# A change to a kernel

A Trainium2 kernel in raw Bass. Each change is traced through the code before it is run; then its result is given, and at the end why.

## The inputs

From the reference program:

~~~python
D_MODEL = 2048
BATCH = 1
SEQ = 256
DEPTH = 1
N_MIXERS = 4
MEM_LEN = 256
RMS_EPS = 1e-6
NEG = -1e30
BIG = 1e30
SSD_EXPAND = 2
SSD_D_INNER = SSD_EXPAND * D_MODEL
SSD_HEAD_DIM = 64
SSD_N_HEADS = SSD_D_INNER // SSD_HEAD_DIM
SSD_N_GROUPS = 8
SSD_HPG = SSD_N_HEADS // SSD_N_GROUPS
SSD_D_STATE = 128
SSD_CONV = 4
SSD_CHUNK = 128
SSD_CONV_DIM = SSD_D_INNER + 2 * SSD_N_GROUPS * SSD_D_STATE
SSD_IN_DIM = SSD_D_INNER + SSD_CONV_DIM + SSD_N_HEADS
NSA_HEAD_DIM = 128
NSA_N_HEADS = D_MODEL // NSA_HEAD_DIM
NSA_KV_GROUPS = 4
NSA_HPG = NSA_N_HEADS // NSA_KV_GROUPS
NSA_KV_DIM = NSA_KV_GROUPS * NSA_HEAD_DIM
NSA_CMP_BLOCK = 32
NSA_CMP_STRIDE = 16
NSA_CMP_HIDDEN = 256
NSA_SLC_BLOCK = 64
NSA_TOPK = 16
NSA_N_LOCAL = 2
NSA_WINDOW = 512
NSA_Q_BLOCK = 64
NSA_WIN_Q_BLOCK = 128
NSA_IN_DIM = NSA_N_HEADS * NSA_HEAD_DIM + 6 * NSA_KV_DIM + 3 * NSA_N_HEADS
SGU_CHUNK = 128
SGU_WIDTH = 2 * D_MODEL
SGU_GROUPS = 8
SGU_GROUP_DIM = SGU_WIDTH // SGU_GROUPS
XA_HEADS = 4
def setup_inputs(seed=0):
    out = dict(first_inputs(seed))
    for name, value in second_inputs(seed + 1).items():
        if name != "x":
            out[name + "_2"] = value
    return out
def setup_inputs(seed=0):
    import zlib
    import numpy as np
    out = dict(_drawn_inputs(seed))
    spreads = {}
    factors = {'ffn_conv_b': 3.42,
     'kv_norm_g_2': 8.0,
     'fgate_b_2': 64.0,
     'norm1_g_2': 5.354,
     'norm2_g_2': 8.0,
     'conv_b_2': 8.0,
     'final_g_2': 7.958}
    for name, (base, spread) in spreads.items():
        noise = np.random.default_rng([zlib.crc32(name.encode()), seed]).standard_normal(out[name].shape)
        drawn = base * np.exp(spread * noise) if base else spread * noise
        out[name] = __import__('jax').numpy.asarray(drawn.astype(out[name].dtype))
    for name, factor in factors.items():
        out[name] = (out[name] * factor).astype(out[name].dtype)
    return out
~~~

## The kernel

This version passes the check below. Parts that the changes do not touch are left out, as marked.

~~~python
from contextlib import ExitStack
import numpy as np
import concourse.bass as bass
from concourse import mybir
F32 = mybir.dt.float32
F32R = mybir.dt.float32r
ALU = mybir.AluOpType
ACT = mybir.ActivationFunctionType
AX_X = mybir.AxisListType.X
P = 128
L = 256
TT = L // P
D = 2048
KC = D // P
BLK = 512
# ... lines 16 to 19 left out
GROUPS, HPG, HD, NST = 8, 8, 64, 128
HEADS = GROUPS * HPG
DI = HEADS * HD
XS_COL, B_COL, C_COL, DT_COL = DI, 2 * DI, 2 * DI + GROUPS * NST, 2 * DI + 2 * GROUPS * NST
CONV_CH = (DI + 2 * GROUPS * NST) // P
SSD_TAPS = 4
# ... lines 26 to 28 left out
FC = F // P
FB = F // BLK
FFN_TAPS = 3
# ... lines 32 to 62 left out
U_SSD = 0
BCD = 2 * NST + HEADS
# ... lines 65 to 89 left out
N_X, N_Y, N_P1, N_H1, N_MEM, N_P2, N_H2, N_P3, N_1, N_CKV, N_2, N_FIN = range(12)
TRANSPOSED = [N_X, N_H1, N_MEM, N_H2, N_1, N_2]
BY_TILE = [N_H1, N_H2, N_1, N_2]
BY_GROUP = [N_X, N_MEM]
FIRST_TILE_ORDER = (1, 0, 2, 3)
FIRST_TILE_BANK = (1, 0, 2, 3)
# ... lines 96 to 101 left out
TURNED = [k for k, (_kind, _, _) in enumerate(IN2_UNITS) if _kind not in ("odd", "bv")]
# ... lines 103 to 118 left out
    use, n = {}, [0] * 4
    for name, i, b in order:
        use[name, i] = (b, n[b])
# ... lines 122 to 124 left out
T_PLAN = [("params0", (0, 0, 1, 0)), (N_X, (2,) * 4), ("params", (1, 1, 1, 0)),
# ... lines 126 to 133 left out
class Chain:
    def __init__(self, eng, sem):
        self.eng, self.sem, self.n, self.reg, self.per = eng, sem, 0, None, 0
    def __call__(self, ins):
        self.n += 1
        ins.then_inc(self.sem, 1)
        self.eng.wait_ge(self.sem, self.n if self.reg is None else self.reg * self.per + self.n)
# ... lines 141 to 150 left out
def program(nc, I, out):
    with ExitStack() as ctx:
        def sb(name, shape, dt=F32):
            return ctx.enter_context(nc.sbuf_tensor(name, shape, dt))
        def sem(name):
            return ctx.enter_context(nc.semaphore(name))
        hT = sb("hT", [P, KC, 2, L], F32R)
        hT_hi, hT_lo = hT[:, :, 0, :], hT[:, :, 1, :]
        raw = sb("raw", [P, 4, 4 * BLK])
        w_hi = sb("w_hi", [P, 4, 4 * BLK], F32R)
        w_lo = sb("w_lo", [P, 4, 4 * BLK], F32R)
# ... lines 162 to 257 left out
        PB = [ctx.enter_context(nc.psum_tensor(f"PB{k}", [P, BLK], F32)) for k in range(4)]
# ... lines 259 to 269 left out
        hi_ready, lo_ready = sem("hi_ready"), sem("lo_ready")
        quad_used = sem("quad_used")
        proj_evac = sem("proj_evac")
        tf = [sem(f"t{b}_full") for b in range(4)]
        te = [sem(f"t{b}_empty") for b in range(4)]
        xs_hi, xs_lo = sem("xs_hi"), sem("xs_lo")
        consts_ready, cols_ready = sem("consts_ready"), sem("cols_ready")
        rows0_landed, rows_landed = sem("rows0_landed"), sem("rows_landed")
# ... lines 278 to 283 stand in the diff
        ph_full = [sem(f"ph{b}_full") for b in range(4)]
        ph_empty = [sem(f"ph{b}_empty") for b in range(4)]
        bank_done, bank_squared = sem("bank_done"), sem("bank_squared")
        h_hi_done = sem("h_hi_done")
        exp_asked, exp_done = sem("exp_asked"), sem("exp_done")
        da_ready, acsT_ready, acsT_stored = sem("da_ready"), sem("acsT_ready"), sem("acsT_stored")
        acs_landed, diff_made, diff_ready = sem("acs_landed"), sem("diff_made"), sem("diff_ready")
        decay_ready, m_ready = sem("decay_ready"), sem("m_ready")
# ... lines 292 to 315 left out
        def quad(buf, j, n):
            return buf[:, j, :].rearrange("p (c n) -> p c n", c=4)[:, :, 0:n]
# ... lines 318 to 331 left out
        def col(name, k):
            return cols[:, bass.ds(k + COLS[name][0], 1)]
# ... lines 334 to 337 left out
        def keys(tt, causal=True):
# ... lines 339 to 341 left out
        ragged = [slice(0, P), slice(P, P + L)]
# ... lines 343 to 353 left out
        def h_bank(n, tt, b):
            if tt == 0 and n in BY_TILE:
                at = FIRST_TILE_BANK[b]
                return PB[at], ph_full[at], ph_empty[at], BY_TILE.index(n)
            if n in BY_GROUP:
                at, use = group_at(tt, b)
                return T[at], tf[at], te[at], TB[n][at] + use
            return T[b], tf[b], te[b], TB[n][b] + (tt if n not in BY_TILE else 0)
        def t_idx(n):
            return TRANSPOSED.index(n)
        def split_count(n, tt, b):
            if n in BY_GROUP:
                return 8 * t_idx(n) + 2 * b + tt + 1
            at = FIRST_TILE_ORDER.index(b) if tt == 0 and n in BY_TILE else b
            return 8 * t_idx(n) + 4 * tt + at + 1
# ... lines 369 to 382 left out
        def acc_landed(engine, k, unit, tt, nb):
            if tt == TT - 1 and nb == NB - 1:
                engine.wait_ge(quad_used, 4 * unit)
# ... lines 386 to 393 left out
        DOWN = {"wout": (U_WOUT, X_WOUT, DI // P // 4, bigc), "xo": (U_XO, X_XO, 1, xa_oT),
                "dn1": (U_DN1, X_DN1, FC // 4, bigc), "wo2": (U_WO2, X_WO2, KC // 4, mixT),
                "dn2": (U_DN2, X_DN2, FC // 4, bigc)}
        FFN = {1: (U_UP1, E_UP1, TB["up1"], "ffn_conv_w", "ffn_conv_b"),
# ... lines 398 to 407 left out
        def store_bank(engine, nb):
            s = slice(nb * BLK, (nb + 1) * BLK)
            engine.wait_ge(out_ready, nb)
            engine.dma_start(out[0, P:2 * P, s], tmp_big[:, 1, s]).then_inc(out_stored, 16)
        def gain_bank(engine, nb):
            s = slice(nb * BLK, (nb + 1) * BLK)
# ... lines 414 to 416 left out
        def _(sp):
            def load_up(q, w, c0, n, first=False, js=range(4)):
                for j in js:
                    if not first:
                        sp.wait_ge(lo_ready, q - 3 + j)
                    sp.dma_start(quad(raw, j, n), w[:, 4 * j:4 * j + 4, bass.ds(c0, n)]).then_inc(raw_landed[j], 16)
            def load_halves(q, w, c0):
                for j in range(4):
                    sp.wait_ge(lo_ready, q - 3 + j)
                    sp.dma_start(wide(raw, j), w[:, 8 * (j % 2):8 * (j % 2) + 8, bass.ds(c0 + 2 * NST * (j // 2), 2 * NST)])\
                        .then_inc(raw_landed[j], 16)
            def load_down(name):
                unit, _, n, _ = DOWN[name]
                def rows(q, chunk):
                    for j in range(4):
                        sp.wait_ge(lo_ready, q - 3 + j)
                        sp.dma_start(raw[:, j, :], down_w[name][:, bass.ds(chunk + j, 1), :].rearrange("p c n -> p (c n)"))\
# ... lines 434 to 444 left out
            def load_bcd(j):
                for c0, n, at, landed_at in ((B_COL, NST, 0, raw_landed), (C_COL, NST, NST, c_landed), (DT_COL, HEADS, 2 * NST, dt_landed)):
                    sp.dma_start(quad(raw, j, BCD)[:, :, at:at + n], w_ssd[:, 4 * j:4 * j + 4, c0:c0 + n]).then_inc(landed_at[j], 16)
            def load_x(j, tt, landed_at):
                at = slice(j * BLK, (j + 1) * BLK)
                sp.dma_start(xt[:, tt, at], I["x"][0, tt * P:(tt + 1) * P, at]).then_inc(landed_at, 16)
# ... lines 451 to 457 left out
            load_halves(4 * (U_SSD + 1), w_ssd, XS_COL)
            load_up(4 * (U_SSD + 2), w_ssd, 0, BLK)
            with nc.sync.Fori(2, GROUPS + 1) as g1:
                q = g1 * 12 + (4 * U_SSD - 12)
                for j in range(4):
                    sp.wait_ge(lo_ready, q - 3 + j)
                    for k in range(2):
                        sp.dma_start(quad(raw, j, 2 * NST)[:, :, k * NST:(k + 1) * NST],
# ... lines 466 to 476 left out
            for k, (kind, _, c) in enumerate(IN2_UNITS):
# ... lines 478 to 483 left out
                for j in range(4):
                    sp.wait_ge(lo_ready, 4 * U_ODD - 3 + j)
# ... lines 486 to 497 left out
        def _(pool):
# ... lines 499 to 538 left out
            def exponents(g):
# ... lines 540 to 542 left out
                for c in range(TT):
                    e = ssd_m[:, :, c * P:(c + 1) * P]
                    at_s = acs[:, c, bass.ds(g * HPG, HPG)].unsqueeze(2).broadcast_to([P, HPG, P])
                    ins = nc.gpsimd.tensor_tensor(e, e, at_s, ALU.subtract)
# ... lines 547 to 646 left out
        def _(act):
            def hi(q, land, j, n=4 * BLK, land_sem=None, first=False):
                act.wait_ge(land_sem or raw_landed[j], land)
                if not first:
                    act.wait_ge(quad_used, q - 3 + j)
                dst, src = (w_hi[:, j, :], raw[:, j, :]) if n == 4 * BLK else (quad(w_hi, j, n), quad(raw, j, n))
                nc.scalar.activation(dst, src, ACT.Copy).then_inc(hi_ready, 1)
# ... lines 654 to 656 left out
            def hi_bc(g, j):
                act.wait_ge(c_landed[j], g * 16 + 16)
                hi(g * 12 + 4 * U_SSD, g * 48 + landed(U_SSD), j, 2 * NST)
            def evac(q, pair, dst, norm, n=BLK, func=ACT.Copy, c0=0):
                act.wait_ge(rstd_done, nth(norm, TT - 1))
                act.wait_ge(quad_used, q + 4)
                for tt in range(TT):
                    ins = nc.scalar.activation(dst[:, tt, 0:n], PB[2 * pair + tt][:, c0:c0 + n], func, scale=rstd(norm)[:, tt:tt + 1])
# ... lines 665 to 667 left out
            def h_hi(n, tt, gain, k0, quads=None, banks=range(4)):
                for b in banks:
                    if quads is not None:
                        act.wait_ge(quad_used, quads + b)
                    bank, full, _, uses = h_bank(n, tt, b)
                    act.wait_ge(full, uses + 1)
                    for c in range(4):
                        k = 4 * b + c
                        ins = nc.scalar.activation(hT_hi[:, k, tt * P:(tt + 1) * P], bank[:, c * P:(c + 1) * P], ACT.Copy,
                                                   scale=col(gain, k0 + k))
                    ins.then_inc(h_hi_done, 1)
            def down_first(name, ready, js=range(4)):
                unit, _, _, src = DOWN[name]
                act.wait_ge(quad_used, 4 * unit - 3)
                for j in js:
                    ready(j)
                    nc.scalar.activation(hT_hi[:, j, :], src[:, j, :], ACT.Copy).then_inc(xs_hi, 1)
            def down_rest(name):
                unit, _, n, src = DOWN[name]
                with nc.scalar.Fori(0, n - 1) as i:
                    for j in range(4):
                        hi(i * 4 + 4 * (unit + 1), i * 16 + landed(unit + 1), j)
                        nc.scalar.activation(hT_hi[:, j, :], chunk(src, i * 4 + (4 + j)), ACT.Copy).then_inc(xs_hi, 1)
            def y_round(j, k):
                nc.scalar.activation(as_tokens(hT_hi[:, j, :]), y_tokens(chunk(bigc, k)), ACT.Copy, scale=col("ssd_norm_g", k))\
                    .then_inc(xs_hi, 1)
            def wout_first():
                act.wait_ge(quad_used, 4 * U_WOUT - 3)
# ... lines 696 to 703 left out
            def square_bank(n, tt, nb, src, scratch, each=None):
# ... lines 705 to 708 left out
                elif each is not None:
# ... lines 710 to 718 left out
            def after_down(unit, post, n, k, gain, k0, scratch=xn_big):
                if post is not None:
                    square_sums(post, k, unit, 0)
                hi_unit(unit, js=(0, 1))
                h_hi(n, 0, gain, k0, None, FIRST_TILE_ORDER[0:1])
                hi_unit(unit, js=(2,))
                if post is not None:
                    square_sums(post, k, unit, 1, (0,))
                act.wait_ge(quad_used, 4 * unit - 1)
                h_hi(n, 0, gain, k0, None, FIRST_TILE_ORDER[1:2])
                if post is not None:
                    square_sums(post, k, unit, 1, (1, 2, 3))
                act.wait_ge(quad_used, 4 * unit)
                h_hi(n, 0, gain, k0, None, FIRST_TILE_ORDER[2:3])
                hi_unit(unit, js=(3,))
                h_hi(n, 0, gain, k0, None, FIRST_TILE_ORDER[3:4])
                square_residual(n, k, 0, scratch)
                h_hi(n, 1, gain, k0, None, (0, 1))
                square_residual(n, k, 1, scratch)
                h_hi(n, 1, gain, k0, None, (2, 3))
            def hi_bcd(j):
# ... lines 740 to 758 stand in the diff
                evac(4 * U_SSD, 0, sp_tmp[0].rearrange("p (a h) -> p a h", a=TT), N_X, HEADS, c0=2 * NST)
                evac(4 * U_SSD, 0, u_bc0, N_X, 2 * NST)
            def time_steps_exp():
                act.wait_ge(small_landed, 48)
                nc.scalar.activation(a_log, a_log, ACT.Exp).then_inc(exp_done, 1)
                act.wait_ge(exp_asked, 1)
                nc.scalar.activation(sp_tmp[2], sp_tmp[2], ACT.Exp).then_inc(exp_done, 1)
# ... lines 766 to 768 left out
            def last_y_out():
                act.wait_ge(y_moved, 256 * (GROUPS - 1))
                for b in range(2):
                    act.wait_ge(tf[2 + b], tb[2 + b] + GROUPS + 1)
                    for c in range(2):
                        k = (GROUPS - 1) * 4 + (2 * b + c)
                        ins = nc.scalar.activation(y_tokens(bigc[:, k, :]), as_tokens(T2[2 + b][:, c, :]), ACT.Copy)
                    ins.then_inc(te[2 + b], 1)
            def half_low(q, pair, dst):
                act.wait_ge(quad_used, q)
                for f in range(2):
                    ins = nc.scalar.activation(dst[:, f, :], PB[2 * pair + f][:, L:2 * L], ACT.Copy)
                ins.then_inc(ssd_low, 1)
            def group(g, prev, nxt):
                q = g * 12 + 4 * U_SSD
                land = lambda k: g * 48 + landed(U_SSD + k)
# ... lines 785 to 793 left out
                else:
                    hi(q + 4, land(1), 0)
                    for tt in range(TT):
                        square(N_X, tt, xt[:, tt, :], xn_big[:, tt, :])
# ... lines 798 to 817 left out
                for k in range(2):
                    c = g + (32 + 8 * k)
                    ins = nc.scalar.activation(bc[:, k, :], u_bc[:, k, :] if prev else T2[0][:, k, :], ACT.Identity, bias=col("ssd_conv_b", c),
                                               scale=col("ssd_conv_w", c + (SSD_TAPS - 1) * CONV_CH))
# ... lines 822 to 832 left out
                for k in range(4):
                    c = g * 4 + k
                    ins = nc.scalar.activation(xc[:, k, :], u_xs[:, k, :], ACT.Identity, bias=col("ssd_conv_b", c),
                                               scale=col("ssd_conv_w", c + (SSD_TAPS - 1) * CONV_CH))
# ... lines 837 to 850 left out
                evac(q + 8, 1, zs, N_X, BLK, ACT.Silu)
# ... lines 852 to 858 left out
            after_down(U_XQ, N_P1, N_H1, 1, "norm_pre", KC)
            def hi_mem(b):
                for tt in range(TT):
                    h_hi(N_MEM, tt, "norm_mem", 0, 4 * U_XQ + 1, (b,))
            def square_mem():
                for tt in range(TT):
                    for k, half_ in enumerate(mem_cols[tt]):
                        at = TT * tt + k
                        act.wait_ge(mem_landed[tt], 32)
                        ins = nc.scalar.activation(xn_big[:, tt, k * 1024:(k + 1) * 1024], half_, ACT.Square, accum_out=ssq_parts[:, at:at + 1])
# ... lines 869 to 893 left out
            def prob_out(h):
                b = h % 2
                xa_full(act, b, 2 + h // 2)
                nc.scalar.activation(probT[h], T[b][:, :], ACT.Copy).then_inc(te[b], 1)
# ... lines 898 to 913 left out
            after_down(U_UP1, N_P2, N_H2, 2, "norm_pre", 2 * KC)
            def ffn(n, norm, down_name):
                unit, _, tb, cw, cb = FFN[n]
                m0 = (n - 1) * FB
                u0 = (n - 1) * (2 * FB - 1)
                def conv(i, dst, src, c0, tap):
                    for k in range(4):
                        c = i * 4 + k
                        ins = nc.scalar.activation(dst(c, k), src(k), ACT.Identity, bias=col(cb, c + c0),
                                                   scale=col(cw, c + (c0 + (FFN_TAPS - 1) * 2 * FC)))
                    ins.then_inc(tap, 1)
                def low_out(q, banks, dst):
                    act.wait_ge(quad_used, q + 4)
                    for f in range(4):
                        ins = nc.scalar.activation(dst[:, f, :], banks[f][:, L:2 * L], ACT.Copy)
# ... lines 929 to 946 left out
                def pair(i, first=False, last=False):
# ... lines 948 to 953 left out
                    if first:
                        evac(q, 0, u2[:, 0], norm)
# ... lines 956 to 977 left out
            def unit_evac(k):
                kind, half_, _ = IN2_UNITS[k]
# ... lines 980 to 988 left out
            def unit_low(k, a):
# ... lines 990 to 993 left out
                act.wait_ge(quad_used, 4 * (U_IN2 + k) + 2 * a + 2)
                for f in range(2):
                    ins = nc.scalar.activation(staged(k)[:, 2 * a + f, :], PB[2 * a + f][:, L:2 * L], ACT.Copy)
# ... lines 997 to 1003 left out
            def in2_copy(name, i, dst, src, func=ACT.Copy, scale=1.0):
                in2_full(act, name, i)
                nc.scalar.activation(dst, src, func, scale=scale).then_inc(te[in2_bank(name, i)], 1)
# ... lines 1007 to 1055 left out
            act.wait_ge(rstd_done, nth(N_FIN, 1))
            s = slice(0, 2 * BLK)
            nc.scalar.activation(tmp_big[:, 1, s], tmp_big[:, 1, s], ACT.Copy, scale=rstd(N_FIN)[:, 1:2]).then_inc(scaled_out, 1)
            act.wait_ge(scaled_out, 1)
            act.dma_start(out[0, P:2 * P, s], tmp_big[:, 1, s]).then_inc(out_stored, 16)
        @block.tensor
        def _(pe):
            def bank_free(b, uses):
# ... lines 1064 to 1080 stand in the diff
                            nc.tensor.matmul(o, h, wh[:, c, :], start=(j == first and c == 0), stop=False)
                            nc.tensor.matmul(o, h, wl[:, c, :], start=False, stop=False)
                            ins = nc.tensor.matmul(o, l, wh[:, c, :], start=False, stop=(j == last and c == 3))
                            if (c, t) in between:
                                between[c, t]()
                        if c in between:
                            between[c]()
                    return ins
                by_tile = norm is not None and norm[0] in BY_TILE
# ... lines 1090 to 1096 stand in the diff
                    for j in FIRST_TILE_ORDER:
                        split(0, j)
                        pe.wait_ge(lo_ready, q + j + 1)
                        products(j, (0,), FIRST_TILE_ORDER[0], FIRST_TILE_ORDER[3],
                                 {1 + b: lambda b=b: norm_transposes(norm[0], norm[1], 1, (b,)) for b in range(2)}
                                 if j == FIRST_TILE_ORDER[3] else {})
# ... lines 1103 to 1116 stand in the diff
                    if by_tile and j == 0:
                        norm_transposes(norm[0], norm[1], 1, (2, 3))
                    if after and j in after:
                        after[j]()
            def down(name, plan, then=None):
                unit, xi, n, _ = DOWN[name]
                def tile(j, tt, first, last, banks=range(NB)):
                    h, l = (t[:, j, tt * P:(tt + 1) * P] for t in (hT_hi, hT_lo))
                    for a, w in ((h, w_hi), (h, w_lo), (l, w_hi)):
                        for nb in banks:
                            ins = nc.tensor.matmul(acc[tt][nb][:, :], a, w[:, j, nb * BLK:(nb + 1) * BLK],
                                                   start=(first and j == 0 and a is h and w is w_hi),
                                                   stop=(last and j == 3 and a is l))
                    return ins
                def operands(q, xq, j):
                    pe.wait_ge(xs_lo, xq + j + 1)
                    pe.wait_ge(lo_ready, q + j + 1)
                def first_unit_in_parts(q, xq):
                    for part, (tt, banks, free, hooks) in enumerate(plan):
                        free()
                        for j in range(4):
# ... lines 1138 to 1140 left out
                            if part == len(plan) - 1:
                                ins.then_inc(quad_used, 1)
                            if j in hooks:
                                hooks[j]()
                def first_unit(q, xq, last):
                    for tt in range(TT):
                        for part, (banks, free, hooks) in enumerate(plan[tt]):
                            free()
                            for j in range(LAST_QUADS[tt] if last else 4):
# ... lines 1150 to 1152 left out
                                if tt == 1 and part == len(plan[tt]) - 1:
                                    ins.then_inc(quad_used, 1)
# ... lines 1155 to 1160 left out
                def last_unit(q, xq):
                    for tt in range(TT):
                        for j in range(LAST_QUADS[tt]):
# ... lines 1164 to 1166 left out
                            if tt == 1:
                                ins.then_inc(quad_used, 1)
                                turn_first(j)
                        by_bank(q, xq, tt, False)
                def turn_first(at):
                    if then is not None and at in FIRST_TILE_AT:
                        norm_transposes(then, xt, 0, (FIRST_TILE_AT[at],))
                def by_bank(q, xq, tt, first):
# ... lines 1175 to 1178 left out
                    for nb in range(NB):
                        end = tt == TT - 1 and nb == NB - 1
                        for j in quads:
                            ins = tile(j, tt, first, True, (nb,))
                            if j == 3:
                                ins.then_inc(quad_used if end else bank_done, 1)
# ... lines 1185 to 1188 left out
                else:
                    first_unit_in_parts(4 * unit, xi)
                    with nc.tensor.Fori(0, n - 2) as i:
                        for j in range(4):
                            operands(i * 4 + 4 * (unit + 1), i * 4 + (xi + 4), j)
                            tile(j, 0, False, False)
                            tile(j, 1, False, False).then_inc(quad_used, 1)
# ... lines 1196 to 1198 left out
            def by_tile(free0, free1):
# ... lines 1200 to 1203 left out
            def norm_transposes(n, src, tt, banks=range(4)):
                for b in banks:
                    bank, full, empty, uses = h_bank(n, tt, b)
                    if uses:
                        pe.wait_ge(empty, uses)
                    pe.wait_ge(x_new, x_count(BY_TILE.index(n) + 1, tt, max(b, FIRST_TILE_BANK[b]) if tt == 0 else b))
                    for c in range(4):
                        k = 4 * b + c
                        ins = nc.tensor.transpose(bank[:, c * P:(c + 1) * P], src[:, tt, k * P:(k + 1) * P], ident[:, :])
                    ins.then_inc(full, 1)
            def turn_group(n, b, tiles=range(TT)):
                for tt in tiles:
                    bank, full, empty, uses = h_bank(n, tt, b)
                    if n == N_X and b == 0:
                        pe.wait_ge(x0_landed[tt], 16)
                    elif n == N_X:
                        pe.wait_ge(x_landed[b], 32)
                    else:
                        pe.wait_ge(mem_landed[tt], 32)
                    if uses:
                        pe.wait_ge(empty, uses)
                    for c in range(4):
                        k = 4 * b + c
                        part = xt[:, tt, k * P:(k + 1) * P] if n == N_X else mem_cols[tt][b // 2][:, k % 8 * P:(k % 8 + 1) * P]
                        ins = nc.tensor.transpose(bank[:, c * P:(c + 1) * P], part, ident[:, :])
                    ins.then_inc(full, 1)
            def turn_block(b0, uses, stage):
                for b in range(2):
                    bank_free(b0 + b, uses[b])
# ... lines 1233 to 1241 left out
            def warm(n):
                for _ in range(n):
                    nc.tensor.matmul(T[3][:, 0:P], ident[:, :], ident[:, :], start=True, stop=True)
            warm(6)
            pe.wait_ge(rows0_landed, 16 * sum(r < FIRST_ROWS for _, _, r, _ in ROW_LOADS))
            nc.tensor.transpose(T[2][:, 0:FIRST_ROWS], rows[0:FIRST_ROWS, 0, :], ident[0:FIRST_ROWS, 0:FIRST_ROWS]).then_inc(tf[2], 1)
            def turn_other_rows():
                pe.wait_ge(rows_landed, 16 * sum(r >= FIRST_ROWS for _, _, r, _ in ROW_LOADS))
# ... lines 1250 to 1277 left out
            def half_unit(q, js, views, pair, after):
                k = 0
                for j in js:
                    wh, wl = views(j)
                    pe.wait_ge(lo_ready, q + j + 1)
                    for c in range(KC // len(js)):
                        both = hT[:, k, :, :].rearrange("p a t -> p (a t)")
                        for f in range(2):
                            s = slice(f * P, (f + 1) * P)
                            nc.tensor.matmul(PB[2 * pair + f][:, :], wh[:, c, s], both, start=(k == 0), stop=False)
                        for f in range(2):
                            s = slice(f * P, (f + 1) * P)
                            ins = nc.tensor.matmul(PB[2 * pair + f][:, 0:L], wl[:, c, s], hT_hi[:, k, :], start=False, stop=(k == KC - 1))
                        k += 1
                    ins.then_inc(quad_used, 1)
                    if j in after:
                        after[j]()
# ... lines 1295 to 1310 left out
            def diagonal(g):
                pe.wait_ge(m_ready, g + 1)
                pe.wait_ge(te[1], t1_back(g) + 1)
                for c in range(TT):
                    bank_free(2 + c, g + tb[2 + c])
                    for h in range(HPG):
                        for r in range(2):
                            rows_ = slice(r * HD, (r + 1) * HD)
# ... lines 1319 to 1326 left out
                turn_block(2, [tb[2 + b] + GROUPS for b in range(2)], yg)
            def group(g, prev):
                q = g * 12 + 4 * U_SSD
                late = (lambda f: lambda: f(g - 1)) if prev else (lambda f: lambda: None)
                if prev:
                    pe.wait_ge(xs_joined[1], g)
                    half_unit(q, range(4), lambda j: (quad(w_hi, j, 2 * NST), quad(w_lo, j, 2 * NST)), 0, {1: late(back_xs)})
                    pe.wait_ge(proj_evac, g + (E_Z - 1))
                else:
# ... lines 1336 to 1343 stand in the diff
                    pe.wait_ge(bc_joined, g)
                else:
                    pe.wait_ge(proj_evac, E_BC)
                half_unit(q + 4, (2, 3), both_wide, 0, {} if prev else {2: lambda: (cumulative_sums(), turn_bc0())})
                pe.wait_ge(xs_joined[0], g + 1)
                up(q + 8, 1, BLK, None, {0: lambda: cb_products(g)})
            group(0, False)
            with nc.tensor.Fori(1, GROUPS - 1) as g:
# ... lines 1352 to 1405 left out
            up(4 * U_XQ, 0, XW, None, {1: lambda: turn_group(N_MEM, 0), 3: lambda: (turn_group(N_MEM, 1), turn_group(N_MEM, 2))}, (N_H1, xt))
            up(4 * U_K, 1, XW, None, {1: lambda: turn_group(N_MEM, 3), 2: lambda: xa_turn(0, E_XQ, u2[:, 0])}, (N_MEM, None))
            up(4 * U_V, 0, XW, E_XQ, {0: lambda: xa_turn(1, E_K, u2[:, 1]), 1: xa_first_scores, 2: xa_next_scores, 3: xa_last_probs})
# ... lines 1409 to 1412 left out
            def up_turned(q, banks, free, after={}, uses=None):
                for j in range(4):
                    wh, wl = quad(w_hi, j, BLK), quad(w_lo, j, BLK)
                    pe.wait_ge(lo_ready, q + j + 1)
                    for c in range(4):
                        k = 4 * j + c
                        both = hT[:, k, :, :].rearrange("p a t -> p (a t)")
                        for f in range(4):
                            s = slice(f * P, (f + 1) * P)
# ... lines 1422 to 1424 left out
                            if uses is not None and k == KC - 1:
                                ins.then_inc(uses[f], 1)
                            ins = nc.tensor.matmul(banks[f][:, 0:L], wl[:, c, s], hT_hi[:, k, :], start=False, stop=(k == KC - 1))
                    ins.then_inc(quad_used, 1)
                    if j in after:
                        after[j]()
            def ffn(n, norm, down_name, done, then):
                unit, e0, tb, _, _ = FFN[n]
# ... lines 1433 to 1450 left out
                def val(i, after={}):
                    up_turned(i * 8 + 4 * (unit + 1), T, lambda f: bank_free(f, i + tb[f]), after, tf)
                def gate(i, free):
                    up_turned(i * 8 + 4 * unit, PB, free)
                up(4 * unit, 0, BLK, None, None, (norm, xt))
# ... lines 1456 to 1461 left out
                down(down_name, by_tile(lambda: pe.wait_ge(gate_bank_taken, g0 + 4 * (FB - 1)), lambda: banks_free(done)), then)
# ... lines 1463 to 1467 left out
            def turn_unit(k):
                pe.wait_ge(proj_evac, E_IN2 + k)
                for b in range(2):
                    bank = PB[2 * (k % 2) + b]
                    for c in range(2):
                        for tt in range(TT):
                            ins = nc.tensor.transpose(bank[:, c * L + tt * P:c * L + (tt + 1) * P],
# ... lines 1475 to 1486 left out
            def turn_uk(b):
                pe.wait_ge(uk_landed, 16)
                in2_empty("ukT", b)
                for h in (2 * b, 2 * b + 1):
                    for r in range(2):
                        at = 2 * (h % 2) + r
                        ins = nc.tensor.transpose(T[b][:, at * P:(at + 1) * P], w_uk[:, h, r * P:(r + 1) * P], ident[:, :])
# ... lines 1494 to 1517 left out
            def index_pair(n):
# ... lines 1519 to 1522 left out
                for tt in range(TT):
                    for b in range(2):
                        half_ = slice(b * ID, (b + 1) * ID)
# ... lines 1526 to 1584 left out
            for k, (kind, half_, _) in enumerate(IN2_UNITS):
                hooks = {j: lambda f=4 * k + j: attention(f) for j in range(4)}
                q = 4 * (U_IN2 + k)
                if k in HALVES:
                    for a in range(2):
# ... lines 1590 to 1595 left out
                        half_unit(q, (2 * a, 2 * a + 1), lambda j: (wide(w_hi, j), wide(w_lo, j)), a, hooks)
# ... lines 1597 to 1599 left out
                up(q, half_ if kind == "bv" else k, ODD if kind == "odd" else BLK, None, hooks, (N_1, xt) if k == 0 else None)
# ... lines 1601 to 1607 left out
        def _(dve):
# ... lines 1609 to 1614 left out
            def lo(q, j, n=4 * BLK):
                dve.wait_ge(hi_ready, q + j + 1)
                dst, src, h = (w_lo[:, j, :], raw[:, j, :], w_hi[:, j, :]) if n == 4 * BLK else \
                    (quad(w_lo, j, n), quad(raw, j, n), quad(w_hi, j, n))
                V.tensor_tensor(dst, src, h.bitcast(F32), ALU.subtract).then_inc(lo_ready, 1)
            def lo_unit(unit, n=4 * BLK, js=range(4)):
                for j in js:
                    lo(4 * unit, j, n)
# ... lines 1623 to 1632 left out
            def h_lo(n, tt, gain, k0, banks=range(4)):
                for b in banks:
                    bank, _, empty, _ = h_bank(n, tt, b)
                    dve.wait_ge(h_hi_done, split_count(n, tt, b))
                    for c in range(4):
                        k = 4 * b + c
                        s = slice(tt * P, (tt + 1) * P)
                        ins = V.scalar_tensor_tensor(hT_lo[:, k, s], bank[:, c * P:(c + 1) * P], col(gain, k0 + k),
                                                     hT_hi[:, k, s].bitcast(F32), ALU.mult, ALU.subtract)
                    ins.then_inc(empty, 1)
            def down_first(name, js=range(4)):
                _, xi, _, src = DOWN[name]
                for j in js:
                    dve.wait_ge(xs_hi, xi + j + 1)
                    V.tensor_tensor(hT_lo[:, j, :], src[:, j, :], hT_hi[:, j, :].bitcast(F32), ALU.subtract).then_inc(xs_lo, 1)
            def y_rest(j, k):
                for tt in range(TT):
                    ins = V.scalar_tensor_tensor(as_tokens(hT_lo[:, j, :])[:, tt], y_tokens(chunk(bigc, k))[:, tt], col("ssd_norm_g", k),
                                                 as_tokens(hT_hi[:, j, :])[:, tt].bitcast(F32), ALU.mult, ALU.subtract)
# ... lines 1652 to 1662 left out
            def down_rest(name):
                unit, xi, n, src = DOWN[name]
                with V.Fori(0, n - 1) as i:
                    for j in range(4):
                        lo(i * 4 + 4 * (unit + 1), j)
                        dve.wait_ge(xs_hi, i * 4 + (xi + 4 + j + 1))
                        V.tensor_tensor(hT_lo[:, j, :], chunk(src, i * 4 + (4 + j)), hT_hi[:, j, :].bitcast(F32), ALU.subtract)\
                            .then_inc(xs_lo, 1)
            def branch_mean(post, tt, scale):
                s1 = ssq(post)[:, tt:tt + 1]
                bank_sums(post, tt)
                if scale is not None:
                    own(V.tensor_tensor(s1, s1, scale[:, tt:tt + 1], ALU.mult))
                    own(V.tensor_tensor(s1, s1, scale[:, tt:tt + 1], ALU.mult))
                mean(post, tt, D)
            def branch_scaled(post, tt, k, banks):
                dve.wait_ge(gain_landed, 16 * k)
                marks = []
                for nb in banks:
                    s = slice(nb * BLK, (nb + 1) * BLK)
# ... lines 1683 to 1688 left out
            def branch_added(post, tt, scale, marks, third=None):
                r1 = rstd(post)[:, tt:tt + 1]
                dve.wait_ge(rstd_done, nth(post, tt))
                if scale is not None and tt == 0:
                    own(V.tensor_tensor(r1, r1, scale[:, tt:tt + 1], ALU.mult))
                for nb in range(NB):
                    s = slice(nb * BLK, (nb + 1) * BLK)
                    dve.wait_ge(dve_own, marks[nb])
                    V.scalar_tensor_tensor(xt[:, tt, s], tmp_big[:, tt, s], r1, xt[:, tt, s], ALU.mult, ALU.add).then_inc(x_new, 1)
                    if third is not None and nb == 2:
                        third()
            def product_added(tt, k, unit, src, third=None):
                for nb in range(NB):
                    s = slice(nb * BLK, (nb + 1) * BLK)
                    acc_landed(dve, k, unit, tt, nb)
                    V.tensor_tensor(xt[:, tt, s], acc[tt][nb][:, :], src[:, tt, s], ALU.add).then_inc(x_new, 1)
                    if third is not None and nb == 2:
                        third()
            def after_down(unit, k, post, scale, n, gain, k0):
                def scaled(tt, banks):
                    return [] if post is None else branch_scaled(post, tt, k, banks)
                def added(tt, marks, third=None):
                    if post is None:
                        product_added(tt, k, unit, xn_big, third)
                    else:
                        branch_added(post, tt, scale, marks, third)
                marks = scaled(0, range(NB))
                if post is not None:
                    branch_mean(post, 0, scale)
                added(0, marks)
                lo_unit(unit, js=(0, 1))
                h_lo(n, 0, gain, k0, FIRST_TILE_ORDER[0:1])
                marks = scaled(1, (0,))
                lo_unit(unit, js=(2,))
                h_lo(n, 0, gain, k0, FIRST_TILE_ORDER[1:2])
                marks += scaled(1, (1, 2, 3))
                h_lo(n, 0, gain, k0, FIRST_TILE_ORDER[2:3])
                lo_unit(unit, js=(3,))
                h_lo(n, 0, gain, k0, FIRST_TILE_ORDER[3:4])
                added(1, marks, lambda: h_lo(n, 1, gain, k0, (0,)))
                h_lo(n, 1, gain, k0, (1, 2, 3))
# ... lines 1730 to 1742 left out
                for k in range(terms - 1, 0, -1):
                    own(V.scalar_tensor_tensor(tmp[7], tmp[7], 1.0 / (2 * k + 1), tmp[6], ALU.add, ALU.mult))
                own(V.scalar_tensor_tensor(tmp[7], tmp[7], 1.0, tmp[5], ALU.add, ALU.mult))
                own(V.scalar_tensor_tensor(tmp[0], tmp[7], 2.0, tmp[1], ALU.mult, ALU.add))
            def tap(dst, src, shift, w):
                return V.scalar_tensor_tensor(dst[:, shift:L], src[:, 0:L - shift], w, dst[:, shift:L], ALU.mult, ALU.add)
            dve.wait_ge(tf[2], 1)
# ... lines 1750 to 1770 stand in the diff
                for b in range(2):
                    dve.wait_ge(tf[b], TB["params"][b] + 1)
                    c0 = P + b * BLK
                    n = min(BLK, NCOL - c0)
                    V.tensor_copy(cols[:, c0:c0 + n], T[b][:, 0:n]).then_inc(te[b], 1)
                dve.wait_ge(te[1], TB["params"][1] + 1)
                signal(cols_ready)
            def time_steps():
# ... lines 1779 to 1781 left out
                dve.wait_ge(rstd_done, nth(N_X, TT - 1))
                for tt in range(TT):
                    V.tensor_scalar(ssd_diag[:, tt, :], ident[:, :], rstd(N_X)[:, tt:tt + 1], None, ALU.mult)
# ... lines 1785 to 1790 left out
            def sums():
# ... lines 1792 to 1794 left out
                own(V.tensor_tensor(dte, T[2][:, 128:192], acs[:, 0, :], ALU.subtract))
# ... lines 1796 to 1820 left out
            def bc_taps(g, prev):
                dve.wait_ge(bc_tap, g + 1)
                for t in range(SSD_TAPS - 2, -1, -1):
                    for k in range(2):
                        ins = tap(bc[:, k, :], u_bc[:, k, :] if prev else T2[0][:, k, :], SSD_TAPS - 1 - t,
                                  col("ssd_conv_w", g + (32 + 8 * k + t * CONV_CH)))
# ... lines 1827 to 1829 left out
            def xs_taps(g):
                dve.wait_ge(xs_tap, g + 1)
                for t in range(SSD_TAPS - 2, -1, -1):
                    for k in range(4):
                        ins = tap(xc[:, k, :], u_xs[:, k, :], SSD_TAPS - 1 - t, col("ssd_conv_w", g * 4 + (k + t * CONV_CH)))
# ... lines 1835 to 1884 left out
            def group(g, prev, nxt):
                q = g * 12 + 4 * U_SSD
# ... lines 1887 to 1891 left out
                for j in range(4):
# ... lines 1893 to 1895 left out
                    if not prev:
                        if j == 0:
                            means(N_X, D)
# ... lines 1899 to 1943 left out
            after_down(U_XQ, 1, N_P1, rstd(N_Y), N_H1, "norm_pre", KC)
            def lo_mem(b):
                for tt in range(TT):
                    h_lo(N_MEM, tt, "norm_mem", 0, (b,))
# ... lines 1948 to 1952 left out
            def xa_turned(use, dst, scale):
                for b in range(2):
                    xa_full(dve, b, use)
                    V.tensor_scalar(dst[:, 2 * b:2 * b + 2, :], T2[b], scale, None, ALU.mult).then_inc(te[b], 1)
            for j in range(3):
                lo_unit(U_K, js=(j,))
                lo_mem(j)
            lo_unit(U_K, js=(3,))
            lo_mem(3)
            lo_unit(U_V, js=(0,))
# ... lines 1963 to 2001 left out
            def ffn(n, norm, down_name):
                unit, _, tb, cw, cb = FFN[n]
                m0, u0 = (n - 1) * FB, (n - 1) * (2 * FB - 1)
                def spread_rstd():
                    dve.wait_ge(rstd_done, nth(norm, TT - 1))
# ... lines 2007 to 2075 left out
            def unit_out(k):
                kind, half_, _ = IN2_UNITS[k]
# ... lines 2078 to 2282 left out
~~~

## The check

Each version is built for the chip and then run in the instruction-level simulator with its race detector on. The run must end, and the outputs must be finite and agree with the reference within bounds. A version can fail by a data race, a semaphore race, a deadlock, NaN or inf, wrong values, a read of memory that it has not written, or a refusal by the build. The simulator fills memory that was never written with NaN and refuses most reads of bytes that still belong to an earlier tile. The race detector takes semaphore waits and drains, with what follows from them, as order. Queue order serves between TensorE's matmuls and transposes, except in the row-tile case below; on another engine it does not order a compute instruction's write after an earlier compute instruction's read, whatever the distance. It also counts as data races, when nothing orders them, two engines on one PSUM bank and 32-partition quadrant, reads included; two matmuls from different row tiles of one tiling mode into one bank and quadrant; and two Pool instructions in which different Q7 cores both read or both write the same 16 partitions, the cores being counted from each operand's start partition. A wait on an engine's compute instruction covers its earlier compute instructions. Most reads of SBUF or PSUM bytes last written under another tensor's name are refused, padding included.

## Change 1, to the kernel above

~~~diff
--- before.py
+++ after.py
@@ -278,6 +278,7 @@
         x_landed = [sem(f"x_landed{b}") for b in range(NB)]
         x0_landed = [sem(f"x0_landed{tt}") for tt in range(TT)]
         part_hi, part_lo = sem("part_hi"), sem("part_lo")
+        x_hi_part, x_lo_part = sem("x_hi_part"), sem("x_lo_part")
         mem_landed = [sem(f"mem_landed{tt}") for tt in range(TT)]
         small_landed = sem("small_landed")
         sq_done, ms_done, rstd_done = sem("sq_done"), sem("ms_done"), sem("rstd_done")
@@ -740,19 +741,29 @@
                 act.wait_ge(c_landed[j], 16)
                 act.wait_ge(dt_landed[j], 16)
                 act.wait_ge(raw_landed[j], landed(U_SSD))
+                if j:
+                    nc.scalar.activation(quad(w_hi, j, BCD), quad(raw, j, BCD), ACT.Copy).then_inc(hi_ready, 1)
+                    return
                 for c in range(4):
                     nc.scalar.activation(quad(w_hi, j, BCD)[:, c], quad(raw, j, BCD)[:, c], ACT.Copy).then_inc(hi_ready if c == 3 else part_hi, 1)
             load_rows(act, True)
             act.wait_ge(pool_own, 2)
             nc.scalar.activation(mx[:, 0:1], ones[:, 0:1], ACT.Copy)
+            def x_hi(j, tt):
+                bank, full, _, uses = h_bank(N_X, tt, j)
+                act.wait_ge(full, uses + 1)
+                for c in range(4):
+                    k = 4 * j + c
+                    nc.scalar.activation(hT_hi[:, k, tt * P:(tt + 1) * P], bank[:, c * P:(c + 1) * P], ACT.Copy, scale=col("norm_pre", k))\
+                        .then_inc(h_hi_done if c == 3 else x_hi_part, 1)
             act.wait_ge(cols_ready, 1)
-            h_hi(N_X, 0, "norm_pre", 0, None, (0,))
+            x_hi(0, 0)
             hi_bcd(0)
-            h_hi(N_X, 1, "norm_pre", 0, None, (0,))
+            x_hi(0, 1)
             for j in range(1, 4):
-                for tt in range(TT):
-                    h_hi(N_X, tt, "norm_pre", 0, None, (j,))
                 hi_bcd(j)
+                for tt in range(TT):
+                    x_hi(j, tt)
             tb = TB["ssd"]
             tb = TB["ssd"]
             def time_steps_out():
@@ -1064,17 +1075,22 @@
                 if not isinstance(uses, int) or uses:
                     pe.wait_ge(te[b], uses)
             def up(q, pair, n, evac_before, after=None, norm=None, inside={}, entry=False):
-                def part_ready(j, c):
+                def entry_ready(j, tt, c):
+                    if j == 0 and tt == 0:
+                        if c < 3:
+                            pe.wait_ge(part_lo, c + 1)
+                        else:
+                            pe.wait_ge(lo_ready, q + 1)
                     if c < 3:
-                        pe.wait_ge(part_lo, 3 * j + c + 1)
+                        pe.wait_ge(x_lo_part, 6 * j + 3 * tt + c + 1)
                     else:
-                        pe.wait_ge(lo_ready, q + j + 1)
+                        split(tt, j)
                 def products(j, tt, first=0, last=3, between={}):
                     wh, wl = quad(w_hi, j, n), quad(w_lo, j, n)
                     for c in range(4):
                         k = 4 * j + c
                         if entry:
-                            part_ready(j, c)
+                            entry_ready(j, tt[0], c)
                         for t in tt:
                             o = PB[2 * pair + t][:, 0:n]
                             h, l = (a[:, k, t * P:(t + 1) * P] for a in (hT_hi, hT_lo))
@@ -1090,7 +1106,7 @@
                 def split(tt, j):
                     _, _, empty, uses = h_bank(norm[0], tt, j)
                     pe.wait_ge(empty, uses + 1)
-                by_quad = norm is not None and norm[0] in BY_GROUP
+                by_quad = norm is not None and norm[0] in BY_GROUP and not entry
                 if evac_before is not None:
                     pe.wait_ge(proj_evac, evac_before)
                 if by_tile:
@@ -1103,14 +1119,15 @@
                 for j in range(4):
                     if by_quad:
                         split(0, j)
-                    if entry and j == 0:
-                        products(0, (0,), between={1: inside[0][0]})
-                        split(1, 0)
-                        products(0, (1,), between={1: inside[0][1]}).then_inc(quad_used, 1)
+                    if entry:
+                        if j:
+                            pe.wait_ge(lo_ready, q + j + 1)
+                        products(j, (0,), between=inside.get(j, {}))
+                        products(j, (1,)).then_inc(quad_used, 1)
                         continue
                     if norm is not None:
                         split(1, j)
-                    if not by_tile and not entry:
+                    if not by_tile:
                         pe.wait_ge(lo_ready, q + j + 1)
                     ins = products(j, (1,) if by_tile else (0, 1), between=inside.get(j, {}))
                     ins.then_inc(quad_used, 1)
@@ -1336,8 +1353,8 @@
                     turn_group(N_X, 0, (0,))
                     warm(7)
                     up(q, 0, BCD, None, None, (N_X, None),
-                       {0: (lambda: turn_group(N_X, 0, (1,)), lambda: turn_group(N_X, 1)),
-                        **{j: {1: lambda b=j + 1: turn_group(N_X, b)} for j in (1, 2)}}, True)
+                       {0: {1: lambda: turn_group(N_X, 0, (1,)), 3: lambda: turn_group(N_X, 1)},
+                        **{j: {3: lambda b=j + 1: turn_group(N_X, b)} for j in (1, 2)}}, True)
                 both_wide = lambda j: (wide(w_hi, j), wide(w_lo, j))
                 half_unit(q + 4, (0, 1), both_wide, 1, {0: late(scan)} if prev else {0: turn_other_rows})
                 if prev:
@@ -1750,21 +1767,32 @@
             V.tensor_copy(cols[:, 0:FIRST_ROWS], T[2][:, 0:FIRST_ROWS]).then_inc(te[2], 1)
             dve.wait_ge(te[2], 1)
             signal(cols_ready)
-            def lo_bcd(j):
+            def lo_bcd0():
                 for c in range(4):
                     if c < 3:
-                        dve.wait_ge(part_hi, 3 * j + c + 1)
+                        dve.wait_ge(part_hi, c + 1)
                     else:
-                        dve.wait_ge(hi_ready, 4 * U_SSD + j + 1)
-                    V.tensor_tensor(quad(w_lo, j, BCD)[:, c], quad(raw, j, BCD)[:, c], quad(w_hi, j, BCD)[:, c].bitcast(F32), ALU.subtract)\
+                        dve.wait_ge(hi_ready, 4 * U_SSD + 1)
+                    V.tensor_tensor(quad(w_lo, 0, BCD)[:, c], quad(raw, 0, BCD)[:, c], quad(w_hi, 0, BCD)[:, c].bitcast(F32), ALU.subtract)\
                         .then_inc(lo_ready if c == 3 else part_lo, 1)
-            h_lo(N_X, 0, "norm_pre", 0, (0,))
-            lo_bcd(0)
-            h_lo(N_X, 1, "norm_pre", 0, (0,))
+            def x_lo(j, tt):
+                bank, _, empty, _ = h_bank(N_X, tt, j)
+                for c in range(4):
+                    if c < 3:
+                        dve.wait_ge(x_hi_part, 6 * j + 3 * tt + c + 1)
+                    else:
+                        dve.wait_ge(h_hi_done, split_count(N_X, tt, j))
+                    k = 4 * j + c
+                    at = slice(tt * P, (tt + 1) * P)
+                    V.scalar_tensor_tensor(hT_lo[:, k, at], bank[:, c * P:(c + 1) * P], col("norm_pre", k), hT_hi[:, k, at].bitcast(F32),
+                                           ALU.mult, ALU.subtract).then_inc(empty if c == 3 else x_lo_part, 1)
+            x_lo(0, 0)
+            lo_bcd0()
+            x_lo(0, 1)
             for j in range(1, 4):
-                for tt in range(TT):
-                    h_lo(N_X, tt, "norm_pre", 0, (j,))
-                lo_bcd(j)
+                lo_unit(U_SSD, BCD, (j,))
+                for tt in range(TT):
+                    x_lo(j, tt)
             def other_cols():
                 dve.wait_ge(tf[2], TB["params"][2] + 1)
                 V.tensor_copy(cols[:, FIRST_ROWS:P], T[2][:, FIRST_ROWS:P]).then_inc(te[2], 1)
~~~

### Trace

1. The hunks, in order.
 - Semaphores: `x_hi_part, x_lo_part` are added.
 - ACT: `hi_bcd(j)` converts a whole quad in one instruction for j ≥ 1, so `part_hi` counts only quad 0. `x_hi(j, tt)` replaces `h_hi(N_X, ...)`, with an increment per 128-column chunk. For j ≥ 1, `hi_bcd(j)` now precedes the two `x_hi`. Buffers: `w_hi`, `raw`, `hT_hi`, banks T.
 - PE, `part_ready`: becomes `entry_ready(j, tt, c)` over `part_lo`, `lo_ready`, `x_lo_part` and `te`.
 - PE, `by_quad`: excludes the entry call.
 - PE, loop: entry runs tile 0, then tile 1, for each j, with `quad_used` after tile 1.
 - PE, hooks: `inside` becomes dictionaries keyed by c.
 - DVE: `lo_bcd0` serves quad 0, `lo_unit(U_SSD, BCD, (j,))` serves the others, and `x_lo(j, tt)` replaces `h_lo(N_X, ...)` chunk by chunk. Buffers: `w_lo`, `hT_lo`, banks T, `te`.

2. Weight counts. Quad 0 gives `part_hi` 1, 2, 3, then `hi_ready` 1. `lo_bcd0` waits 1, 2, 3 and then `4 * U_SSD + 1` = 1, since `U_SSD = 0`. It raises `part_lo` to 3 and `lo_ready` to 1. For j = 1, 2, 3 `hi_bcd` raises `hi_ready` to 2, 3, 4. `lo` waits `q + j + 1` = 2, 3, 4 and raises `lo_ready` to the same values. PE waits `part_lo` 1..3 only at j = 0, tt = 0, and `lo_ready` `q + j + 1` for the rest. The counts agree, and no wait on `part_lo` or `part_hi` asks for more than 3 in the printed lines.

3. Activation counts. Each `x_hi` gives three `x_hi_part` and one `h_hi_done`. Order (0,0), (0,1), (1,0), ..., (3,1) makes `x_hi_part` 6j + 3tt + c + 1: 1 at the first chunk, 16 for (2,1,0), 24 at the end. `h_hi_done` after (j, tt) is 2j + tt + 1, which `split_count` gives for N_X, as `t_idx(N_X)` = 0. `x_lo_part` follows the same formula on DVE, and PE waits `6 * j + 3 * tt + c + 1`. ACT is the only printed incrementer of `x_hi_part`, DVE of `x_lo_part`; the counts close without ambiguity.

4. Does PE read an operand too early? At chunk c < 3 it waits for `x_lo`'s chunk, which itself waited for `x_hi`'s chunk, so both `hT_lo` and `hT_hi` are covered. At c = 3 `split(tt, j)` waits for `te`, raised by the last chunk of `x_lo`. Weights at j = 0 come with tile 0 and stay for tile 1. This closes.

5. Can the new order deadlock? PE issues `turn_group(N_X, 0, (0,))` before `up`. ACT runs `x_hi(0, 0)` and `hi_bcd(0)`, and DVE answers with `x_lo(0, 0)` and `lo_bcd0`. PE passes c = 0 and c = 1 and turns tile 1 of group 0, which is what `x_hi(0, 1)` waits for. After c = 3 PE turns group 1. If that needs a bank of group 0, the `te` it waits for comes from `x_lo(0, 0)` or `x_lo(0, 1)`, whose transposes are already issued. PE then runs tile 1 of j = 0, which needs `x_lo(0, 1)`.
 At j = 1 `lo_ready` 2 needs `hi_bcd(1)`, which sits behind `x_hi(0, 1)` only. Group 2 is turned after tile 0 of j = 1, and group 3 after tile 0 of j = 2. Any bank they reuse is one whose group has been turned and whose readers need nothing later. At j = 3 there is no hook and none is needed. The body of `group_at` is left out, but the chain holds for either bank map. No cycle appears.

6. Accumulation. `products(j, (0,), ...)` and `products(j, (1,))` write `PB[0]` and `PB[1]`, with `start` at j = 0, c = 0 and `stop` at j = 3, c = 3 for each. The hooks write T banks, not PB, so interleaved transposes do not clear bits of an open group. `quad_used` rises once per j, after tile 1, and a wait on it covers the earlier tile 0. Values are unaffected.

7. The split of a bank between two engines. Question: while DVE reads chunk 0 of a T bank, where is ACT? The removed `h_hi` raised `h_hi_done` only after all four chunks (`ins.then_inc(h_hi_done, 1)` stood outside the `c` loop), and `h_lo` waited for `split_count` before its first read. So ACT had left the bank before DVE entered it.
 The new ACT loop, for (0,0), reads `bank[:, c * P:(c + 1) * P]` for c = 0 and raises `x_hi_part` to 1. It goes straight on to c = 1, with no wait between. DVE's `dve.wait_ge(x_hi_part, 1)` then passes, and `V.scalar_tensor_tensor(hT_lo[:, 0, at], bank[:, 0:P], ...)` reads the same bank. ACT's read of `bank[:, P:2 * P]` and DVE's read of `bank[:, 0:P]` are ordered by nothing.

8. Are both reads really on one PSUM bank and quadrant? `h_bank(N_X, 0, 0)` returns the same `T[at]` to both engines. The declaration of T is left out, but `nc.tensor.transpose(bank[:, c * P:(c + 1) * P], ...)` writes it, and TensorE writes only PSUM. Four chunks of 128 fp32 columns make 512 × 4 = 2048 bytes, one bank. Both operands span partitions 0–127, so all four quadrants coincide. The PSUM page of the Trainium skill says two engines on one bank and quadrant at once collide, ScalarE read against VectorE read included and disjoint columns included. The stated check counts reads too.

9. Could another wait separate them? ACT's chunk 1 would need a wait on DVE's chunk 0, such as on `x_lo_part`. `x_hi` waits only `full, uses + 1`, once before its loop. DVE's chunk 0 would need to wait for ACT's chunk 3, and it waits for `x_hi_part` 1 only. The first-pass `dve.wait_ge(te[2], 1)` and `cols_ready` precede both. The overlap is open at c = 0, 1, 2 of each of the eight (j, tt) pairs.

10. The remaining places. `hi_bcd` and `lo_bcd0` share only SBUF and work on distinct chunks, so their chunked handover is sound. `col("norm_pre", k)` is read after `cols_ready` by ACT, as before. The new operands of `x_hi` and `x_lo` have the shapes and engines that `h_hi` and `h_lo` used, and the whole-quad ones have the form and engines that `hi` and `lo` use, so the build has no printed cause to refuse.

11. Weighing. Counts, order, values and operands close. The chunked handover of a T bank lets ScalarE and VectorE read the same bank and quadrants without order, from the first bank (0,0) on. The missing order does not depend on the schedule. The forecast is a data race reported as a PSUM bank conflict between `x_hi` and `x_lo`.

Verdict before the run: it fails with a data race (chance of passing: 4 in 100).

### Result

The version failed with a data race.

~~~text
PsumBankConflict: PSUM bank conflict (core 0): DVE READ(T0) and the earlier Activation READ(T0) both use PSUM bank 4, partitions 0-31, and nothing orders them: the earlier instruction is Activation instruction #7 and engine DVE is only synchronized with Activation instructions through #4.
Prior Instruction I-1075 : ACT Activation out=[dt.float32r@hT_set+1536:[[8192, 128], [1, 128]]] in=[dt.float32@T0_set+384:[[512, 128], [1, 128]], 0, dt.float32@cols_set+3:[[1072, 128], [1, 1]], 0] func=ActivationFunctionType.Copy  update:S[h_hi_done]++1
Current Instruction I-10148 : DVE TensorScalarPtr wait:S[x_hi_part]>=1 out=[dt.float32r@hT_set+256:[[8192, 128], [1, 128]]] in=[dt.float32@T0_set:[[512, 128], [1, 128]], dt.float32@cols_set:[[1072, 128], [1, 1]], dt.float32@hT_set:[[8192, 128], [1, 128]]] op0=AluOpType.mult reverse0=False op1=AluOpType.subtract reverse1=False apply_transpose=False is_tensor_scalar_addr=False is_scalar_tensor_tensor=True is_tensor_tensor_scan=False negate_second_output=False  update:S[x_lo_part]++1
~~~

## Trying a fix

Steps 7 and 8 found this fault. The message's DVE read of `T0` at chunk 0, waiting `x_hi_part` >= 1, meets ACT's read at `T0_set+384`, chunk 3, which raises `h_hi_done`. DVE is synchronized through Activation instruction #4 only; that read is #7. One wait per bank must cover it.

~~~diff
--- before.py
+++ after.py
@@ -279,5 +279,5 @@
         x0_landed = [sem(f"x0_landed{tt}") for tt in range(TT)]
         part_hi, part_lo = sem("part_hi"), sem("part_lo")
-        x_hi_part, x_lo_part = sem("x_hi_part"), sem("x_lo_part")
+        x_lo_part = sem("x_lo_part")
         mem_landed = [sem(f"mem_landed{tt}") for tt in range(TT)]
         small_landed = sem("small_landed")
@@ -755,6 +755,6 @@
                 for c in range(4):
                     k = 4 * j + c
-                    nc.scalar.activation(hT_hi[:, k, tt * P:(tt + 1) * P], bank[:, c * P:(c + 1) * P], ACT.Copy, scale=col("norm_pre", k))\
-                        .then_inc(h_hi_done if c == 3 else x_hi_part, 1)
+                    ins = nc.scalar.activation(hT_hi[:, k, tt * P:(tt + 1) * P], bank[:, c * P:(c + 1) * P], ACT.Copy, scale=col("norm_pre", k))
+                ins.then_inc(h_hi_done, 1)
             act.wait_ge(cols_ready, 1)
             x_hi(0, 0)
@@ -1778,9 +1778,6 @@
             def x_lo(j, tt):
                 bank, _, empty, _ = h_bank(N_X, tt, j)
+                dve.wait_ge(h_hi_done, split_count(N_X, tt, j))
                 for c in range(4):
-                    if c < 3:
-                        dve.wait_ge(x_hi_part, 6 * j + 3 * tt + c + 1)
-                    else:
-                        dve.wait_ge(h_hi_done, split_count(N_X, tt, j))
                     k = 4 * j + c
                     at = slice(tt * P, (tt + 1) * P)
~~~

DVE now enters each T bank only after ACT's fourth read of it, and `te` still hands the bank back to PE. `h_hi_done` keeps its count 2j + tt + 1, and `x_lo_part` still releases PE chunk by chunk, so the finer start of the products stays. The wait needs only transposes already issued, so no cycle arises. The remaining risk is a fault in the new entry order that the first message hid, or one in left-out lines such as `group_at`. Chance of passing: 88 in 100.

The patched version passed the check.

The run confirms the cure: with DVE's single `h_hi_done` wait before its loop, the bank conflict is gone and the check passes; the patched version was not run on a chip. The patch gives up the overlap of ACT and DVE inside one bank use, which the rule forbids, and `x_hi_part` with it. `x_lo_part` and the tile-by-tile entry stay. Dropping `x_hi_part` was not tested apart from the moved wait.

## Why change 1 failed

The rule is that two engines on one PSUM bank and 32-partition quadrant, reads included, need order between them; the Trainium skill's PSUM page gives it for ScalarE against VectorE reads. Before change 1, `h_lo` waited for `split_count`, which `h_hi` reached only after its fourth chunk. On a chip, overlapping reads would do harm: the page measured `PSUM_COLLISION` and mostly wrong read data for such pairs.

The trace in hindsight. Steps 7, 8 and 9 decided it, and they hold: the lost order, the shared bank and quadrants, and the absence of any other wait. Step 9's range, c = 0, 1, 2 of eight (j, tt) pairs, recounts correctly.

The counts of steps 2 and 3 recompute: `6j + 3tt + c + 1` is 16 at (2,1,0) and 24 at the end.

Step 5 argues that its chain holds whatever the left-out `group_at` returns. The failing run stopped at the first bank. The patched version keeps the same entry order on PE and ran to its end, so no deadlock showed with the bank map in use. The message also confirms step 8's inference that T lies in PSUM.

To carry over. When a handover between two engines that use one PSUM bank and quadrant, even if both only read it, is cut into column chunks, check that every access of one engine there is ordered against every access of the other. Either the first engine has finished with that bank and quadrant, or it waits for the second before its next access; disjoint columns do not keep them apart.
